# A change to a kernel

A Trainium2 kernel in Tile. Each change is traced through the code before it is run; then its result is given, and at the end why.

## The inputs

From the reference program:

~~~python
D_MODEL = 1024
BATCH = 1
SEQ = 256
DEPTH = 2
WINDOWS = (128, 512, 2048)
DILATIONS = (1, 4, 16)
N_GROUPS = 3
HEADS_PER_GROUP = 8
HEAD_DIM = 128
N_ATTN_HEADS = N_GROUPS * HEADS_PER_GROUP
ATTN_OUT_WIDTH = HEADS_PER_GROUP * HEAD_DIM
QKV_WIDTH = N_GROUPS * 3 * HEADS_PER_GROUP * HEAD_DIM
NUM_BUCKETS = 32
MAX_DISTANCE = 2048
LRU_WIDTH = D_MODEL
LRU_BLOCKS = 4
LRU_BLOCK_WIDTH = LRU_WIDTH // LRU_BLOCKS
LRU_CONV_WIDTH = 4
LRU_C = 8.0
D_FF = 3 * D_MODEL
FFN_CONV_WIDTH = 3
RMS_EPS = 1e-6
NEG_INF = -1e30
N_ATTN_LAYERS = (DEPTH + 1) // 2
N_LRU_LAYERS = DEPTH // 2
DEPTH_2 = 1
CTX_LEN = 256
GRID_W = 64
N_HEADS_GDN = 4
N_HEADS_RET = 4
W_GDN = N_HEADS_GDN * HEAD_DIM
W_RET = N_HEADS_RET * HEAD_DIM
MIX_WIDTH = W_GDN + W_RET
IN_COLS = 4 * W_GDN + 4 * N_HEADS_GDN + 4 * W_RET
CONV_K = 5
CHUNK = 64
D_FF_2 = ((8 * D_MODEL + 3 * 256 - 1) // (3 * 256)) * 256
ROPE_THETA = 10000.0
ROPE_SEQ_PAIRS = 16
ROPE_ROW_PAIRS = 24
ROPE_COL_PAIRS = 24
NORM_EPS = 1e-6
def setup_inputs(seed=0):
    out = dict(first_inputs(seed))
    for name, value in second_inputs(seed + 1).items():
        if name != "x":
            out[name + "_2"] = value
    return out
def setup_inputs(seed=0):
    import zlib
    import numpy as np
    out = dict(_drawn_inputs(seed))
    spreads = {}
    factors = {'lru_ga_b': 8.0,
     'lru_gx_b': 8.0,
     'ada_b_2': 3.05,
     'norm_mix_g_2': 3.425,
     'norm_ffn_g_2': 3.069,
     'gdn_a_log_2': 3.271,
     'gdn_norm_g_2': 8.0,
     'ret_norm_g_2': 6.952}
    for name, (base, spread) in spreads.items():
        noise = np.random.default_rng([zlib.crc32(name.encode()), seed]).standard_normal(out[name].shape)
        drawn = base * np.exp(spread * noise) if base else spread * noise
        out[name] = jnp.asarray(drawn.astype(out[name].dtype))
    for name, factor in factors.items():
        out[name] = (out[name] * factor).astype(out[name].dtype)
    return out
~~~

## The kernel

This version passes the check below. Parts that the changes do not touch are left out, as marked.

~~~python
from contextlib import ExitStack
import numpy as np
import concourse.bass as bass
# ... lines 4 to 9 stand in the diff
PSUM = bass.MemoryType.PSUM
DRAM = bass.MemoryType.DRAM
SEQ = 256
KT = 8
HEADS = 8
NH = 4
# ... lines 16 to 21 left out
SX = 32.0
# ... lines 23 to 27 left out
QSCALE = 128 ** -0.5
TS = (slice(0, 128), slice(128, 256))
# ... lines 30 to 45 left out
class K:
    def __init__(self, tc, ctx, d):
# ... lines 48 to 51 left out
        self.wf = pool("wf", 5)
        self.ws = pool("ws", 10)
        self.act = pool("act", 1)
        self.row = pool("row", 2)
        self.ps = pool("ps", 1, space=PSUM)
# ... lines 57 to 60 left out
        nc.sync.dma_start(self.vec, d["vec"])
        self.ident = self.const.tile([128, 128], F32, name="ident")
        nc.sync.dma_start(self.ident, d["ident"])
        self.one = self.const.tile([128, 1], F32, name="one")
# ... lines 65 to 73 stand in the diff
        while self.credit[name] > 0 and q:
            try:
                self.credit[name] -= next(q[0])
            except StopIteration:
                q.pop(0)
# ... lines 79 to 83 left out
        nc.scalar.activation(hi, src, AF.Copy, scale=scale)
        nc.vector.scalar_tensor_tensor(lo, src, scale, hi, op0=ALU.mult, op1=ALU.subtract)
# ... lines 86 to 89 left out
            f = self.wf.tile([128, CH], F32, name="wf")
            nc.sync.dma_start(f, src[:, c:c + CH])
            hi = self.ws.tile([128, CH], F16, name="wh")
# ... lines 93 to 97 left out
        f = self.wf.tile([128, CH], F32, name="wf")
# ... lines 99 to 102 left out
        (sh, sl), (mh, ml) = st, mv
        nc.tensor.matmul(acc, sh, mh, start=start, stop=False, skip_group_check=True)
        nc.tensor.matmul(acc, sh, ml, start=False, stop=False, skip_group_check=True)
        nc.tensor.matmul(acc, sl, mh, start=False, stop=stop, skip_group_check=True)
    def mm(self, acc, st, mv, start=True, stop=True):
        self.nc.tensor.matmul(acc, st, mv, start=start, stop=stop, skip_group_check=True)
    def tile_fm(self, acc, chunk, h, start=True):
# ... lines 110 to 112 left out
    def spread(self, col, out=None):
        n = col.shape[-1]
        bc = self.ps.tile([128, n, 128], F32, name="stat") if out is None else out
# ... lines 116 to 118 left out
    def rstd(self, st, n):
        nc = self.nc
        m = st.shape[-1]
        s = self.row.tile([128, 8], F32, name="std")
        nc.scalar.activation(s[:, :m], st, AF.Sqrt, scale=1.0 / n, bias=self.eps)
        r = self.row.tile([128, 8], F32, name="rstd")
        nc.vector.reciprocal(r[:, :m], s[:, :m])
        return r[:, :m]
    def sumsq(self, src, scale=1.0):
# ... lines 128 to 134 stand in the diff
            yield st
    def pre_norm(self, gain, shift=None, src=None, dst=None):
        nc = self.nc
        src = self.x if src is None else src
        for st in self.sumsq(src if callable(src) else lambda k: src[:, k]):
            pass
        r = self.spread(self.rstd(st, 1024))
        if dst is None:
            dst = self.act.tile([128, 2, KT, SEQ], F16, name="h")
        hh, hl = dst[:, 0], dst[:, 1]
        for k in range(KT):
            t = self.row.tile([128, SEQ], F32, name="hn", bufs=3)
# ... lines 147 to 151 left out
    def lazy_norm(self, gain, shift=None):
        nc = self.nc
        h = self.act.tile([128, 2, KT, SEQ], F16, name="h")
        gs = self.row.tile([128, KT], F32, name="gs")
        nc.vector.tensor_scalar(gs, gain, SX, None, op0=ALU.mult)
# ... lines 157 to 165 left out
    def accs(self):
        return [self.ps.tile([128, 2, SEQ], F32, name=f"acc{i}") for i in range(4)]
    def post_norm(self, accs, gain, scale):
        nc = self.nc
        gs = self.row.tile([128, KT], F32, name="gs")
        nc.vector.tensor_scalar(gs, gain, scale, None, op0=ALU.mult)
# ... lines 172 to 182 left out
    def project_out(self, accs, src, mv, order=range(KT), fill=None):
# ... lines 184 to 192 left out
    def attention(self):
        nc, tc, d = self.nc, self.tc, self.d
        with ExitStack() as ctx:
            sb = ctx.enter_context(tc.tile_pool(name="at", bufs=2))
            one = ctx.enter_context(tc.tile_pool(name="at1", bufs=1))
            dr = ctx.enter_context(tc.tile_pool(name="atd", bufs=1, space=DRAM))
# ... lines 199 to 227 left out
    def bias_table(self, one, dr):
# ... lines 229 to 234 left out
        rows = dr.tile([24, 384], F32, name="rows")
# ... lines 236 to 242 left out
    def head_bias(self, sb, rows, h):
        tab = sb.tile([128, 3, 256], F32, name="tab")
        src = bass.AP(tensor=rows.tensor, offset=rows.offset + h * 384, ap=[[1, 128], [8 * 384, 3], [1, 256]])
# ... lines 246 to 248 left out
    def head(self, h, s, sb, hx, tab, vv, oh, ol):
# ... lines 250 to 264 left out
        sc = QSCALE / (SX * SX)
        a = slice(None)
        p0 = self.ps.tile([128, 3, 128], F32, name="acc0")
        for g in range(3):
            self.mm3(p0[:, g], pair(q, a, g, TS[0]), pair(k, a, g, TS[0]), g == 0, g == 2)
        nc.vector.scalar_tensor_tensor(lg0, p0, sc, rev(0, 3, 128), op0=ALU.mult, op1=ALU.add)
# ... lines 271 to 274 left out
        p2 = self.ps.tile([128, 256], F32, name="acc2")
# ... lines 276 to 278 left out
        for i, lg in enumerate((lg0, lg1)):
# ... lines 280 to 294 left out
        po = self.ps.tile([128, SEQ], F32, name="acc3")
# ... lines 296 to 300 left out
    def ffn(self, nff, src, h, evac, sp, accs, fill=0.0, tail=4):
# ... lines 302 to 320 left out
    def conv_ffn(self, layer):
        nc, tc, d = self.nc, self.tc, self.d
        with ExitStack() as ctx:
            sb = ctx.enter_context(tc.tile_pool(name="ff", bufs=2))
# ... lines 325 to 331 left out
            def evac(j, u):
                gv = sb.tile([128, 2, SEQ], F32, name="gv")
# ... lines 334 to 336 left out
                for s in range(2):
                    w = s * 24 + j
                    nc.scalar.activation(gv[:, s], u[:, s], AF.Identity, scale=cw[:, 2, w:w + 1],
                                         bias=cb[:, w:w + 1])
# ... lines 341 to 343 left out
                ge = sb.tile([128, SEQ], F32, name="ge")
# ... lines 345 to 368 left out
    def lru(self):
        nc, tc, d = self.nc, self.tc, self.d
        with ExitStack() as ctx:
            sb = ctx.enter_context(tc.tile_pool(name="lr", bufs=2))
            one = ctx.enter_context(tc.tile_pool(name="lr1", bufs=1))
# ... lines 374 to 387 left out
            ge = one.tile([128, KT, SEQ], F32, name="lge")
# ... lines 389 to 404 left out
            for half in range(2):
                us, qs = [], []
                for m in range(half * 4, half * 4 + 4):
# ... lines 408 to 413 left out
                    for w in range(2):
# ... lines 415 to 420 left out
                        th.append(t)
                    u = sb.tile([128, SEQ], F32, name="lu", bufs=4)
                    nc.scalar.activation(u, th[0], AF.Tanh, scale=m2[:, m:m + 1], bias=m2[:, m:m + 1])
                    nc.vector.scalar_tensor_tensor(hs[:, m], th[1], 1.0, xb[:, m], op0=ALU.add, op1=ALU.mult)
                    rc = sb.tile([128, SEQ], F32, name="rc")
                    nc.vector.tensor_scalar(rc, u, 1.0, None, op0=ALU.add)
                    nc.vector.reciprocal(rc, rc)
# ... lines 428 to 435 stand in the diff
                    u, q = us[i], qs[i]
                    nc.scalar.activation(q, q, AF.Sqrt)
                    nc.vector.tensor_tensor(q, q, hs[:, m], op=ALU.mult)
                    nc.vector.tensor_tensor_scan(hs[:, m], u, q, 0.0, op0=ALU.mult, op1=ALU.add)
                    nc.vector.tensor_tensor(hs[:, m], hs[:, m], ge[:, m], op=ALU.mult)
# ... lines 441 to 452 left out
        raw = self.wf.tile([128, CH], F32, name="wf")
        nc.sync.dma_start(raw, self.d[name].to_broadcast([128, CH]))
        cs = pool.tile([128, CH], F32, name="s" + name)
        nc.scalar.activation(cs, raw, AF.Tanh, scale=0.5)
        nc.vector.scalar_tensor_tensor(cs, cs, 1.0, raw, op0=ALU.add, op1=ALU.mult)
        return cs
    def ada_blocks(self, blocks, pairs, pool):
        nc = self.nc
        junk = pool.tile([128, CH], F16, name="junk", bufs=1)
        for b in blocks:
            w = self.wf.tile([128, CH], F32, name="wf")
# ... lines 464 to 467 left out
            yield float(len(pairs))
        s = slice(blocks[0], blocks[-1] + 1)
        for _, dst in pairs:
            nc.vector.tensor_tensor(dst[:, s], dst[:, s], self.v("adab", blocks[0], len(blocks)), op=ALU.add)
    def setup2(self):
        nc, d, c = self.nc, self.d, self.const
        self.mod = c.tile([128, 48], F32, name="mod")
# ... lines 475 to 487 stand in the diff
        nc.vector.tensor_scalar(self.cw2, self.v("cw2").rearrange("p (a b) -> p a b", a=5), INV, None, op0=ALU.mult)
        self.coef = c.tile([128, 8], F32, name="coef")
        nc.scalar.activation(self.coef, self.v("alog"), AF.Exp)
        nc.vector.tensor_scalar(self.coef[:, 0:4], self.coef[:, 0:4], -1.0, None, op0=ALU.mult)
        self.lg = c.tile([128, 8], F32, name="lg")
        lp = self.log1p_exp(self.v("rdl"), 8)
        nc.vector.tensor_scalar(self.lg, self.v("rdl"), 0.0, None, op0=ALU.min)
        nc.vector.tensor_tensor(self.lg, self.lg, lp, op=ALU.subtract)
        self.S = c.tile([128, 8, 128], F32, name="S")
        self.R = c.tile([128, 2, NH, 128], F32, name="R")
    def group(self, name):
        src = self.d["w_in"][["q", "k", "v", "z", "rq", "rk", "rv", "rg"].index(name)]
        return self.weights(src[:, 0:2 * CH]) + self.weights(src[:, 2 * CH:])
# ... lines 501 to 508 stand in the diff
            o = (k % 2) * 512 + i * 128
            self.mm3(acc, pair(chunks[k // 2], slice(None), slice(o, o + 128)), pair(h, slice(None), k),
                     k == 0, k == KT - 1)
        return acc
    def group_tm(self, chunks, h, t):
        acc = self.bank([128, 512])
# ... lines 515 to 519 left out
    def conv_group(self, name, gi, h, norm, extra=1.0):
        nc = self.nc
        dst = self.s1.tile([128, NH, SEQ], F32, name="gk" if name == "k" else "gv")
        chunks = self.group(name)
        for i in range(NH):
            acc = self.group_fm(chunks, h, i)
            w = gi * 4 + i
            o = dst[:, i]
            nc.scalar.activation(o, acc, AF.Copy, scale=self.cw2[:, 2, w:w + 1])
            for s, j in ((slice(2, 256), slice(0, 254)), (slice(1, 256), slice(0, 255)),
                         (slice(0, 255), slice(1, 256)), (slice(0, 254), slice(2, 256))):
                tap = 2 + j.start - s.start
                nc.vector.scalar_tensor_tensor(o[:, s], acc[:, j], self.cw2[:, tap, w:w + 1], o[:, s],
                                               op0=ALU.mult, op1=ALU.add)
            th = self.row.tile([128, SEQ], F32, name="th")
            nc.scalar.activation(th, o, AF.Tanh, scale=0.5)
            nc.vector.scalar_tensor_tensor(o, th, 1.0, o, op0=ALU.add, op1=ALU.mult)
            yield 2.7
# ... lines 538 to 544 stand in the diff
            r = self.rstd(st, 4)
            yield 1.8
            for i in range(0, NH, 2):
                bc = self.spread(r[:, i * 2:i * 2 + 4], self.up.tile([128, 4, 128], F32, name="u"))
                nc.vector.scalar_tensor_tensor(dst[:, i:i + 2], dst[:, i:i + 2], 0.5 * extra,
                                               bc.rearrange("p (a b) -> p a b", a=2), op0=ALU.mult, op1=ALU.mult)
                yield 1.0
        return dst
    def token_major(self, src, name, scale=1.0):
        nc = self.nc
        dst = self.s2.tile([128, 2, NH, 128], F32, name="t" + name)
# ... lines 556 to 562 left out
    def gates(self, h):
# ... lines 564 to 572 left out
        beta = self.s1.tile([128, 2, 8], F32, name="beta")
        nc.scalar.activation(beta, p[:, :, 8:16], AF.Tanh, scale=0.5 * INV)
        nc.vector.tensor_scalar(beta, beta, 0.5, 0.5, op0=ALU.mult, op1=ALU.add)
        yield 1.6
        lp = self.log1p_exp(xa.rearrange("p a b -> p (a b)"), 16)
        gs = self.s1.tile([128, 2, 8], F32, name="gs")
        nc.vector.scalar_tensor_tensor(gs.rearrange("p a b -> p (a b)"), xa.rearrange("p a b -> p (a b)"), 0.0, lp,
                                       op0=ALU.max, op1=ALU.add)
        for t in range(2):
# ... lines 582 to 709 stand in the diff
            for dd in range(2):
                t = step if dd == 0 else 1 - step
                c = t * 2 + dd
                el, ek, sc = sm[:, c, 1, 4:8], sm[:, c, 2, 0:4], sm[:, c, 2, 4:8]
                S = self.S[:, dd * 4:dd * 4 + 4]
                zero = not lat and step == 0
                be = beta[:, t, dd * 4:dd * 4 + 4]
# ... lines 717 to 723 stand in the diff
                        self.mm(p[:, i], k[:, i, TS[t]], S[:, i], i == 0, True)
                    z = self.tmp()
                    for i in range(NH):
# ... lines 727 to 752 stand in the diff
                    if zero:
                        nc.scalar.activation(S, p, AF.Copy)
                    else:
# ... lines 756 to 762 stand in the diff
        pos = self.s0.tile([128, 2, 2], F32, name="rpos")
        nc.sync.dma_start(pos, self.d["rpos"])
        ch = self.group("rk")
# ... lines 766 to 773 left out
            a = self.s0.tile([128, NH, 128], F32, name="e1")
# ... lines 775 to 786 left out
        for dd in range(2):
            p = self.up.tile([128, NH, 128], F32, name="u")
            for t in range(2):
                e = self.s0.tile([128, 4], F32, name="rz")
                nc.vector.tensor_scalar(e, self.lg[:, dd * 4:dd * 4 + 4], pos[:, dd, t:t + 1], None, op0=ALU.mult)
                nc.scalar.activation(e, e, AF.Exp)
                kz = self.s0.tile([128, NH, 128], F32, name="z")
                nc.vector.tensor_tensor(kz, rk[:, t], b3(e), op=ALU.mult)
                for i in range(NH):
                    self.mm(p[:, i], kz[:, i], rv[:, t, i], t == 0 and i == 0, t == 1)
                yield 1.0
            nc.scalar.activation(self.R[:, dd], p, AF.Copy)
    def ret_tables(self):
        nc, s3 = self.nc, self.s3
        dist = s3.tile([128, 4, 384], F32, name="qe")
        nc.sync.dma_start(dist, self.d["dist"])
        self.rrow = s3.tile([128, 2, SEQ], F32, name="rrow")
        nc.sync.dma_start(self.rrow, self.d["rrow"])
        self.decay = s3.tile([128, NH, 384], F32, name="decay")
        for i in range(NH):
            e = [self.tmq().rearrange("p a b -> p (a b)")[:, 0:384] for _ in range(2)]
            for dd in range(2):
                nc.scalar.activation(e[dd], dist[:, dd], AF.Exp, scale=self.lg[:, dd * 4 + i:dd * 4 + i + 1])
                nc.gpsimd.tensor_tensor(e[dd], e[dd], dist[:, 2 + dd], op=ALU.mult)
            nc.gpsimd.tensor_tensor(self.decay[:, i], e[0], e[1], op=ALU.add)
            yield 0.1
    def rope_fm(self, name, h, scale):
        nc, side = self.nc, self.s3
        ch = self.group(name)
        dst = side.tile([128, NH, SEQ], F32, name="l" + name)
        if not hasattr(self, "ropel"):
            self.ropel = side.tile([128, 2, SEQ], F32, name="ropel")
            nc.sync.dma_start(self.ropel, self.d["rope_lat"])
        for i in range(NH):
            acc = self.group_fm(ch, h, i)
            sw = self.row.tile([128, SEQ], F32, name="hn", bufs=3)
            nc.scalar.activation(sw[0:64], acc[64:128], AF.Copy, scale=INV * scale)
            nc.scalar.activation(sw[64:128], acc[0:64], AF.Copy, scale=INV * scale)
            nc.vector.scalar_tensor_tensor(dst[:, i], acc, INV * scale, self.ropel[:, 0], op0=ALU.mult, op1=ALU.mult)
            nc.vector.tensor_tensor(sw, sw, self.ropel[:, 1], op=ALU.mult)
            nc.vector.tensor_tensor(dst[:, i], dst[:, i], sw, op=ALU.add)
            yield 2.7
        return dst
# ... lines 830 to 836 stand in the diff
            nc.vector.scalar_tensor_tensor(dst[:, i], dst[:, i], 1.0, acc, op0=ALU.add, op1=ALU.mult)
            yield 2.7
        return dst
    def retention(self, h, ys):
        nc, side = self.nc, self.s3
        rq = yield from self.rope_fm("rq", h, 1.0)
        rk = yield from self.rope_fm("rk", h, QSCALE)
        ch = self.group("rv")
        rv = side.tile([128, 2, NH, 128], F32, name="rv")
        for t in range(2):
            acc = self.group_tm(ch, h, t)
            nc.scalar.activation(rv[:, t], acc, AF.Copy, scale=INV)
            yield 5.2
        sg = yield from self.silu_group("rg", h)
        oc = self.s2.tile([128, NH, SEQ], F32, name="xt")
        for i in range(NH):
            s = self.bank([128, 2, SEQ])
            for t in range(2):
                self.mm(s[:, t], rk[:, i, TS[t]], rq[:, i], t == 0, True)
            pt = self.tmq().rearrange("p (t a) b -> p t (a b)", t=2)
            nc.vector.tensor_tensor(pt[:, 0], s[:, 0], self.decay[:, i, 128:384], op=ALU.mult)
            nc.vector.tensor_tensor(pt[:, 1], s[:, 1], self.decay[:, i, 0:256], op=ALU.mult)
            o = self.bank([128, SEQ])
# ... lines 860 to 879 stand in the diff
            nc.vector.scalar_tensor_tensor(oc[:, i], oc[:, i], self.hg[:, 1:2], sg[:, i], op0=ALU.mult, op1=ALU.mult)
            yield 0.9
        self.finish(st, oc, ys, 4)
        yield 2.0
    def finish(self, st, oc, ys, base):
# ... lines 885 to 891 left out
    def gdn_out(self, sz, ys):
        nc, side = self.nc, self.s3
        st = self.ps.tile([128, 8], F32, name="stat")
        oc = self.s2.tile([128, NH, SEQ], F32, name="y")
        for t in range(2):
            sq = self.tmp().rearrange("p a b -> p (a b)")
            nc.scalar.activation(sq, self.o[t].rearrange("p a b -> p (a b)"), AF.Square)
            for i in range(NH):
                c = i * 2 + t
                self.mm(st[:, c:c + 1], sq[:, i * 128:i * 128 + 128], self.one, t == 0 and i == 0, True)
            nc.vector.scalar_tensor_tensor(oc[:, :, TS[t]], self.o[t], self.hg[:, 0:1], sz[:, :, TS[t]],
                                           op0=ALU.mult, op1=ALU.mult)
        self.finish(st, oc, ys, 0)
    def lat_mod(self, shift, scale, gain, dst):
        nc = self.nc
        nc.vector.scalar_tensor_tensor(dst, scale, 1.0, gain, op0=ALU.add, op1=ALU.mult)
        return dst, shift
    def ctx_norm(self):
        nc = self.nc
        gs, sh = self.lat_mod(self.cmod[:, 0:8], self.cmod[:, 8:16], self.v("nmg"), self.cgs)
        hc = self.s1.tile([128, 2, KT, SEQ], F16, name="hc")
        def src(k):
# ... lines 914 to 916 left out
        self.pre_norm(gs, sh, src=src, dst=hc)
        self.hc = (hc[:, 0], hc[:, 1])
        yield 4.0
    def ctx_early(self):
        h = self.hc
        self.cb = yield from self.gates(h)
# ... lines 923 to 928 stand in the diff
                next(gen)
            except StopIteration as e:
                return e.value
    def first_block(self, todo):
        tc = self.tc
        if self.second:
            self.s1 = self.ctx.enter_context(tc.tile_pool(name="s1", bufs=1))
# ... lines 936 to 947 left out
        if self.second:
            self.s2 = self.ctx2.enter_context(tc.tile_pool(name="s2", bufs=1))
# ... lines 950 to 952 left out
        self.fill(1e9)
    def block2(self):
        nc, tc, d = self.nc, self.tc, self.d
        self.s3 = self.ctx2.enter_context(tc.tile_pool(name="s3", bufs=1))
        tables = self.ret_tables()
        gs, sh = self.lat_mod(self.mod[:, 0:8], self.mod[:, 8:16], self.v("nmg"), self.cgs)
# ... lines 959 to 975 stand in the diff
        self.gate_add(accs, self.mod[:, 16:24], INV)
        self.ctx2.close()
        with ExitStack() as ctx:
            sb = ctx.enter_context(tc.tile_pool(name="f2", bufs=2))
            self.ffp = ctx.enter_context(tc.tile_pool(name="f2p", bufs=6))
            gs, sh = self.lat_mod(self.mod[:, 24:32], self.mod[:, 32:40], self.v("nfg"), self.cgs)
# ... lines 982 to 999 left out
    def gate_add(self, accs, gate, scale):
        nc = self.nc
        gs = self.row.tile([128, KT], F32, name="gs")
        nc.vector.tensor_scalar(gs, gate, scale, None, op0=ALU.mult)
        for m in range(KT):
            nc.vector.scalar_tensor_tensor(self.x[:, m], accs[m // 2][:, m % 2], gs[:, m:m + 1], self.x[:, m],
                                           op0=ALU.mult, op1=ALU.add)
# ... lines 1007 to 1016 stand in the diff
    if k.second:
        k.setup2()
    k.first_block(todo)
    if k.second:
        k.block2()
    k.store(out)
def t5_bucket(dist):
    max_exact = 16
    dd = np.maximum(dist, 1).astype(np.float64)
# ... lines 1026 to 1035 left out
def constants():
# ... lines 1037 to 1039 left out
    for g in range(3):
        for u in range(384):
            dist = u - 127
            if dist >= 0 and dist % DILATIONS[g] == 0 and dist <= WINDOWS[g]:
                hot[t5_bucket(np.array(dist)), g, u] = 1.0
            else:
                hot[32, g, u] = -1e30
# ... lines 1047 to 1059 stand in the diff
    c["rope_lat"] = np.stack([np.concatenate([cos, cos], 1).T, np.concatenate([-sin, sin], 1).T], axis=1)
    cos, sin = rope_angles(i, np.zeros(256), np.zeros(256))
    t = np.stack([np.concatenate([cos, cos], 1), np.concatenate([sin, sin], 1)], axis=1)
    c["rope_ctx"] = t.reshape(2, 128, 2, 128).transpose(1, 0, 2, 3)
    c["rpos"] = np.stack([255 - i, i]).reshape(2, 2, 128).transpose(2, 0, 1)
    dist = np.arange(384)[None, :] - np.arange(128)[:, None] - 128
    c["dist"] = np.stack([np.maximum(dist, 0), np.maximum(-dist, 0), dist >= 0, dist <= 0], axis=1)
    c["rrow"] = np.broadcast_to(np.stack([i + 1, 256 - i])[None], (128, 2, 256))
    return c
def cols(a, n):
    return np.ascontiguousarray(np.asarray(a).reshape(-1, n, 128).transpose(2, 0, 1).reshape(128, -1))
def ktiles(w):
    k, n = w.shape
    return w.reshape(k // 128, 128, n).transpose(1, 0, 2)
def layout(i):
    i = {k: np.asarray(v) for k, v in i.items()}
    d = constants()
    d["x"] = ktiles(i["x"][0].T)
    d["ctx"] = ktiles(i["ctx_2"][0].T)
# ... lines 1079 to 1094 left out
    blocks = np.empty((4, 6, 128, 3072), np.float32)
# ... lines 1096 to 1132 left out
~~~

## The check

Each version is built for the chip and then run in the instruction-level simulator with its race detector on. The run must end, and the outputs must be finite and agree with the reference within bounds. A version can fail by a data race, a semaphore race, a deadlock, NaN or inf, wrong values, a read of memory that it has not written, or a refusal by the build. The simulator fills memory that was never written with NaN and refuses most reads of bytes that still belong to an earlier tile. Tile gives a tile its slot at its first write; tiles of one tag take their slots in the order in which the code first writes them, while other ready work may be reordered; a deadlock over slots is found when the kernel is built.

## Change 1, to the kernel above

~~~diff
--- before.py
+++ after.py
@@ -4,6 +4,7 @@
 from concourse import mybir
 F32 = mybir.dt.float32
 F16 = mybir.dt.float16
+BF16 = mybir.dt.bfloat16
 AF = mybir.ActivationFunctionType
 ALU = mybir.AluOpType
 AX = mybir.AxisListType
@@ -65,9 +66,9 @@
         nc.gpsimd.memset(self.one, 1.0)
         self.eps = self.const.tile([128, 1], F32, name="eps")
         nc.gpsimd.memset(self.eps, EPS)
-        self.fillers = {"main": [], "ada": []}
-        self.credit = {"main": 0.0, "ada": 0.0}
-        self.lat, self.turn = False, 0
+        self.fillers = {"main": [], "ada": [], "lat": []}
+        self.credit = {"main": 0.0, "ada": 0.0, "lat": 0.0}
+        self.lat, self.q_done, self.turn, self.gturn = False, False, 0, 0
     def fill(self, budget, name="main"):
         q = self.fillers[name]
         self.credit[name] = min(self.credit[name], 0.0) + budget
@@ -128,7 +129,7 @@
         nc = self.nc
         st = self.ps.tile([128, 2], F32, name="stat")
         for k in range(KT):
-            sq = self.row.tile([128, SEQ], F32, name="sq", bufs=4)
+            sq = self.row.tile([128, SEQ], F32, name="sq", bufs=3)
             nc.scalar.activation(sq, src(k), AF.Square, scale=scale)
             for t in range(2):
                 self.mm(st[:, t:t + 1], sq[:, TS[t]], self.one, k == 0 and t == 0, k == KT - 1)
@@ -428,8 +429,7 @@
                     q = sb.tile([128, SEQ], F32, name="lq", bufs=4)
                     nc.vector.scalar_tensor_tensor(q, u, 0.0, rc, op0=ALU.max, op1=ALU.mult)
                     nc.vector.tensor_tensor(q, q, rc, op=ALU.mult)
-                    nc.vector.tensor_scalar(u, u, -1.0, 1.0, op0=ALU.mult, op1=ALU.add)
-                    nc.vector.tensor_tensor(u, u, rc, op=ALU.mult)
+                    nc.vector.tensor_scalar(u, rc, 2.0, -1.0, op0=ALU.mult, op1=ALU.add)
                     us.append(u)
                     qs.append(q)
                 for i, m in enumerate(range(half * 4, half * 4 + 4)):
@@ -475,13 +475,19 @@
         self.cmod = c.tile([128, 16], F32, name="cmod")
         self.tri = c.tile([128, 2, 128], F32, name="tri")
         nc.sync.dma_start(self.tri, d["tri"])
-        self.masks = c.tile([128, 5, 128], F32, name="masks")
+        self.masks = c.tile([128, 4, 128], F32, name="masks")
+        self.maskb = c.tile([128, 2, 128], BF16, name="maskb")
+        self.identb = c.tile([128, 128], BF16, name="identb")
         self.cgs = c.tile([128, KT], F32, name="cgs")
         self.hg = c.tile([128, 2], F32, name="hg")
         nc.vector.tensor_scalar(self.hg, self.vec[:, VEC["gng"][0]:VEC["gng"][0] + 2], 0.5 * INV, None, op0=ALU.mult)
         nc.sync.dma_start(self.masks, d["masks"])
+        big = self.row.tile([128, SEQ], F32, name="sq", bufs=3)
+        nc.sync.dma_start(big, d["big"])
+        nc.scalar.activation(self.maskb, big.rearrange("p (a b) -> p a b", a=2), AF.Copy)
+        nc.scalar.activation(self.identb, self.ident, AF.Copy)
         self.wab = (c.tile([128, 128], F16, name="wabh"), c.tile([128, 128], F16, name="wabl"))
-        wab = self.row.tile([128, SEQ], F32, name="sq", bufs=4)[:, 0:128]
+        wab = self.row.tile([128, SEQ], F32, name="sq", bufs=3)[:, 0:128]
         nc.sync.dma_start(wab, d["w_ab"])
         self.split(self.wab[0], self.wab[1], wab, SW)
         self.cw2 = c.tile([128, 5, 12], F32, name="cw2")
@@ -501,8 +507,9 @@
     def bank(self, shape):
         if not self.lat:
             return self.up.tile(shape, F32, name="u")
-        self.turn ^= 1
-        return self.ps.tile(shape, F32, name=f"acc{2 + self.turn}")
+        self.turn += 1
+        n = self.turn % 2 + 2 if self.q_done else self.turn % 4
+        return self.ps.tile(shape, F32, name=f"acc{n}")
     def group_fm(self, chunks, h, i):
         acc = self.bank([128, SEQ])
         for k in range(KT):
@@ -538,7 +545,7 @@
         if norm:
             st = self.ps.tile([128, 8], F32, name="stat")
             for i in range(NH):
-                sq = self.row.tile([128, SEQ], F32, name="sq", bufs=4)
+                sq = self.row.tile([128, SEQ], F32, name="sq", bufs=3)
                 nc.scalar.activation(sq, dst[:, i], AF.Square)
                 for t in range(2):
                     self.mm(st[:, i * 2 + t:i * 2 + t + 1], sq[:, TS[t]], self.one, i == 0 and t == 0, True)
@@ -582,128 +589,164 @@
             nc.vector.tensor_tensor(gs[:, t], gs[:, t], self.coef, op=ALU.mult)
         return beta, gs
     def gb(self, shape=(128, NH, 128)):
-        if self.lat:
+        self.gturn += 1
+        if self.lat and self.gturn % 3:
             return self.up.tile(list(shape), F32, name="u")
         return self.ps.tile(list(shape), F32, name="g")
     def tmq(self):
         return self.s3.tile([128, NH, 128], F32, name="tmq", bufs=2)
     def tmp(self):
-        return self.s2.tile([128, NH, 128], F32, name="tmp", bufs=6)
-    def gdn(self, k, v, beta, gs, q=None):
+        return self.s2.tile([128, NH, 128], F32, name="tmp", bufs=5)
+    def scale_heads(self, dst, src, cols):
+        for i in range(NH):
+            self.nc.scalar.activation(dst[:, i], src[:, i], AF.Copy, scale=cols[:, i:i + 1])
+    def cumul(self, gs, t, dd, mask):
+        g = self.gb()
+        for i in range(NH):
+            self.mm(g[:, i], gs[:, t, dd * 4 + i:dd * 4 + i + 1].to_broadcast([128, 128]), self.tri[:, dd], i == 0, True)
+        return g, lambda: self.mm(g, self.identb, self.maskb[:, mask:mask + 1].to_broadcast([128, NH, 128]), False, True)
+    def decays(self, beta, gs):
+        nc = self.nc
+        sm = self.s2.tile([128, 4, 4, 8], F32, name="sm")
+        p = self.ps.tile([128, 4, 8], F32, name="stat")
+        for c in range(4):
+            t, dd = c // 2, c % 2
+            src = gs[:, t, dd * 4:dd * 4 + 4]
+            self.mm(p[:, c, 0:4], self.tri[:, dd], src, c == 0, True)
+            self.mm(p[:, c, 4:8], self.one.to_broadcast([128, 128]), src, False, True)
+        nc.vector.tensor_copy(sm[:, :, 0], p)
+        nc.vector.tensor_scalar(sm[:, :, 3, 0:4], sm[:, :, 0, 0:4], -1.0, None, op0=ALU.mult)
+        nc.vector.tensor_tensor(sm[:, :, 2, 0:4], sm[:, :, 0, 4:8], sm[:, :, 0, 0:4], op=ALU.subtract)
+        for dd in range(2):
+            sgn = 1.0 if dd == 0 else -1.0
+            e = lambda i, s: sm[:, dd::2, i, s]
+            nc.scalar.activation(e(2, slice(0, 4)), e(2, slice(0, 4)), AF.Exp, scale=sgn)
+            nc.scalar.activation(e(1, slice(0, 8)), e(0, slice(0, 8)), AF.Exp, scale=sgn)
+        nc.vector.tensor_scalar(sm[:, 0::2, 2, 4:8], sm[:, 0::2, 1, 0:4], -1.0, None, op0=ALU.mult)
+        nc.vector.scalar_tensor_tensor(sm[:, 1::2, 2, 4:8], sm[:, 1::2, 1, 0:4], -1.0, beta[:, :, 4:8],
+                                       op0=ALU.mult, op1=ALU.mult)
+        return sm
+    def blocks(self, ap, size, odd):
+        v = ap.rearrange("p n (g w b) -> p n g w b", w=2, b=size)
+        return v[:, :, :, odd]
+    def merge(self, u, sl, di, dt, zt, dd):
+        nc = self.nc
+        for lv, size in enumerate((16, 32, 64)):
+            last = size == 64
+            z = self.tmp() if last else zt[lv]
+            ze = self.blocks(z, size, 0)
+            p = self.gb((128, NH, 64))
+            for i in range(NH):
+                self.mm(p[:, i], u[:, sl.start + i], self.blocks(dt, size, 0)[:, i], i == 0, True)
+            mk = self.blocks(self.masks[:, 1 + lv:2 + lv], size, 0).to_broadcast([128, NH, 64 // size, size])
+            nc.vector.tensor_tensor(ze, p.rearrange("p n (g b) -> p n g b", b=size), mk, op=ALU.mult)
+            yield 1.0
+            if not last:
+                p = self.gb((128, 2, NH, 64))
+                for i in range(NH):
+                    self.mm(p[:, 0, i], di[:, i], ze[:, i], i == 0, True)
+                for i in range(NH):
+                    self.mm(p[:, 1, i], z[:, i], self.blocks(di, size, 1)[:, i], False, True)
+                for w, o in ((0, self.blocks(dt, size, 0)), (1, self.blocks(di, size, 1))):
+                    nc.vector.tensor_tensor(o, o, p[:, w].rearrange("p n (g b) -> p n g b", b=size), op=ALU.subtract)
+                yield 1.0
+                continue
+            nc.scalar.activation(u[:, sl], di if dd == 0 else dt, AF.Copy)
+            p = self.gb((128, NH, 64))
+            rows = slice(0, 64) if dd == 0 else slice(64, 128)
+            for i in range(NH):
+                if dd == 0:
+                    self.mm(p[0:64, i], z[:, i, 0:64], di[:, i, 64:128], i == 0, True)
+                else:
+                    self.mm(p[:, i], di[:, i], z[:, i, 0:64], i == 0, True)
+            o = u[rows, sl, 64:128] if dd == 0 else u[rows, sl, 0:64]
+            nc.vector.tensor_tensor(o, o, p[rows], op=ALU.subtract)
+            yield 1.0
+    def gdn(self, k, v, beta, gs, lat=False):
         nc, s2, d = self.nc, self.s2, self.d
-        lat = q is not None
         tk = yield from self.token_major(k, "k")
         tv = yield from self.token_major(v, "v", 0.5)
-        if lat:
-            q = yield from q()
-        b3 = lambda a: a.unsqueeze(2).to_broadcast([128, NH, 128])
-        m3 = lambda i: self.masks[:, i].unsqueeze(1).to_broadcast([128, NH, 128])
         u = s2.tile([128, 16, 128], F32, name="U")
         ud = s2.tile([128, 32, 32], F32, name="ud")
         nc.gpsimd.memset(ud, 0.0)
-        sm = s2.tile([128, 4, 4, 8], F32, name="sm")
+        zt = [s2.tile([128, NH, 128], F32, name=f"z{lv}") for lv in range(2)]
+        for z in zt:
+            nc.gpsimd.memset(z, 0.0)
+        sm = self.decays(beta, gs)
         if lat:
             qe = self.s3.tile([128, 4, NH, 128], F32, name="qe")
             pq = self.s3.tile([128, 4, NH, 128], F32, name="pq")
+        yield 1.0
         for t in range(2):
             kp = self.gb()
             for i in range(NH):
                 self.mm(kp[:, i], k[:, i, TS[t]], k[:, i, TS[t]], i == 0, True)
-            kk = self.tmp()
-            nc.scalar.activation(kk, kp, AF.Copy)
-            if lat:
-                kq = self.ps.tile([128, NH, 128], F32, name="g")
-                for i in range(NH):
-                    self.mm(kq[:, i], k[:, i, TS[t]], q[:, i, TS[t]], i == 0, True)
+            kb = [self.tmp(), self.tmp()]
+            for dd in range(2):
+                self.scale_heads(kb[dd], kp, beta[:, t, dd * 4:dd * 4 + 4])
             for dd in range(2):
                 c = t * 2 + dd
-                sgn = 1.0 if dd == 0 else -1.0
-                g = self.gb()
+                g, mask = self.cumul(gs, t, dd, 0)
+                if lat:
+                    nc.scalar.activation(qe[:, c], g, AF.Exp, scale=1.0 if dd == 0 else -1.0)
+                mask()
+                e1 = pq[:, c] if lat and dd == 0 else self.tmp()
                 for i in range(NH):
-                    self.mm(g[:, i], gs[:, t, dd * 4 + i:dd * 4 + i + 1].to_broadcast([128, 128]),
-                            self.tri[:, dd], i == 0, True)
-                dg = self.tmp()
-                gc = sm[:, c, 0, 0:4]
-                nc.vector.tensor_tensor(dg, g, self.ident.unsqueeze(1).to_broadcast([128, NH, 128]), op=ALU.mult)
-                nc.vector.reduce_sum(gc, dg, axis=AX.X)
-                e1 = self.tmp()
-                for i in range(NH):
-                    nc.vector.scalar_tensor_tensor(e1[:, i], g[:, i], gc[:, i:i + 1], self.masks[:, 0],
-                                                   op0=ALU.subtract, op1=ALU.add)
-                nc.scalar.activation(e1, e1, AF.Exp)
-                last = g[:, :, 127 if dd == 0 else 0]
-                eg, el, ek, sc = (sm[:, c, 1, 0:4], sm[:, c, 1, 4:8], sm[:, c, 2, 0:4], sm[:, c, 2, 4:8])
-                nc.vector.tensor_tensor(ek, last, gc, op=ALU.subtract)
-                nc.scalar.activation(ek, ek, AF.Exp, scale=sgn)
-                nc.scalar.activation(el, last, AF.Exp, scale=sgn)
-                nc.scalar.activation(eg, gc, AF.Exp, scale=sgn)
-                if dd == 0:
-                    nc.vector.tensor_scalar(sc, eg, -1.0, None, op0=ALU.mult)
-                else:
-                    nc.vector.scalar_tensor_tensor(sc, eg, -1.0, beta[:, t, 4:8], op0=ALU.mult, op1=ALU.mult)
-                for i in range(NH):
-                    nc.vector.scalar_tensor_tensor(u[:, c * 4 + i], kk[:, i], beta[:, t, dd * 4 + i:dd * 4 + i + 1],
-                                                   e1[:, i], op0=ALU.mult, op1=ALU.mult)
-                if lat:
-                    ge = self.tmp()
-                    nc.scalar.activation(ge, g, AF.Exp, scale=sgn)
-                    nc.gpsimd.tensor_tensor(qe[:, c], q[:, :, TS[t]], ge, op=ALU.mult)
-                    if dd == 1:
-                        e1 = self.tmp()
-                        for i in range(NH):
-                            nc.vector.scalar_tensor_tensor(e1[:, i], g[:, i], gc[:, i:i + 1], self.masks[:, 1],
-                                                           op0=ALU.subtract, op1=ALU.add)
-                        nc.scalar.activation(e1, e1, AF.Exp, scale=-1.0)
-                    nc.vector.tensor_tensor(pq[:, c], kq, e1, op=ALU.mult)
-                yield 2.0
-            yield 1.0
+                    nc.scalar.activation(e1[:, i], g[:, i], AF.Exp, bias=sm[:, c, 3, i:i + 1])
+                nc.vector.tensor_tensor(u[:, c * 4:c * 4 + 4], kb[dd], e1, op=ALU.mult)
+                if lat and dd == 1:
+                    g, mask = self.cumul(gs, t, dd, 1)
+                    mask()
+                    for i in range(NH):
+                        nc.scalar.activation(pq[:, c, i], g[:, i], AF.Exp, scale=-1.0, bias=sm[:, c, 0, i:i + 1])
+                yield 3.0
         for b in range(4):
             s = slice(b * 32, b * 32 + 32)
-            nc.scalar.activation(ud[s, :, 0:16], u[s, :, s].rearrange("p n f -> p f n"), AF.Copy)
+            src = u[s, :, s].rearrange("p n f -> p f n")
+            if b % 2:
+                nc.vector.tensor_copy(ud[s, :, 0:16], src)
+            else:
+                nc.scalar.activation(ud[s, :, 0:16], src, AF.Copy)
         flat = lambda a: a.rearrange("p a b -> p (a b)")
         xt = s2.tile([128, 32, 32], F32, name="xt")
         nc.vector.transpose(flat(xt), flat(ud))
         y = s2.tile([128, 32, 32], F32, name="y")
         nc.sync.dma_start(flat(y), d["eye"].to_broadcast([128, 1024]))
         yt = s2.tile([128, 32, 32], F32, name="ud")
-        for j in range(31):
-            r, n = 31 - j, j + 1
-            o = yt[:, 0:r, 0:n]
-            nc.vector.tensor_tensor(o, xt[:, j + 1:32, j:j + 1].to_broadcast([128, r, n]),
-                                    y[:, j:j + 1, 0:n].to_broadcast([128, r, n]), op=ALU.mult)
-            nc.vector.tensor_tensor(y[:, j + 1:32, 0:n], y[:, j + 1:32, 0:n], o, op=ALU.subtract)
-            if j % 8 == 7:
-                yield 0.5
+        def at(a, row, col, dims):
+            return bass.AP(tensor=a.tensor, offset=a.offset + row * 32 + col, ap=[a.ap[0], [528, 2]] + dims)
+        for j in range(15):
+            r, n = 15 - j, j + 1
+            o = at(yt, 0, 0, [[32, r], [1, n]])
+            low = at(y, j + 1, 0, [[32, r], [1, n]])
+            nc.vector.tensor_tensor(o, at(xt, j + 1, j, [[32, r], [0, n]]), at(y, j, 0, [[0, r], [1, n]]), op=ALU.mult)
+            nc.vector.tensor_tensor(low, low, o, op=ALU.subtract)
+        yield 6.0
         w = s2.tile([128, 32, 32], F32, name="xt")
         nc.vector.transpose(flat(w), flat(y))
         w2 = s2.tile([128, 32, 32], F32, name="ud")
         nc.vector.transpose(w2, y.rearrange("p a b -> p b a"))
-        yield 0.5
-        bd = self.masks[:, 4].rearrange("p (b f) -> p b f", b=4).unsqueeze(1).to_broadcast([128, NH, 4, 32])
+        bd = self.masks[:, 0].rearrange("p (b f) -> p b f", b=4).unsqueeze(1).to_broadcast([128, NH, 4, 32])
         for c in range(4):
-            dd = c % 2
             sl = slice(c * 4, c * 4 + 4)
             di, dt = self.tmp(), self.tmp()
             for o, src in ((di, w), (dt, w2)):
                 nc.vector.tensor_tensor(o.rearrange("p n (b f) -> p n b f", b=4), bd,
                                         src[:, :, sl].rearrange("p f n -> p n f").unsqueeze(2).to_broadcast([128, NH, 4, 32]),
                                         op=ALU.mult)
-            for lv in range(2):
-                z = self.tmp()
-                p = self.gb()
+            yield from self.merge(u, sl, di, dt, zt, c % 2)
+        if lat:
+            q = self.need_q()
+            for t in range(2):
+                kq = self.gb()
                 for i in range(NH):
-                    self.mm(p[:, i], u[:, c * 4 + i], dt[:, i], i == 0, True)
-                nc.vector.tensor_tensor(z, p, m3(2 + lv), op=ALU.mult)
-                yield 1.0
-                for o, left, right in ((dt, di, z), (di, z, di)):
-                    if lv == 1 and (o is di) != (dd == 0):
-                        continue
-                    p = self.gb()
-                    for i in range(NH):
-                        self.mm(p[:, i], left[:, i], right[:, i], i == 0, True)
-                    nc.vector.tensor_tensor(o if lv == 0 else u[:, sl], o, p, op=ALU.subtract)
-                    yield 1.0
-        if lat:
+                    self.mm(kq[:, i], k[:, i, TS[t]], q[:, i, TS[t]], i == 0, True)
+                for dd in range(2):
+                    c = t * 2 + dd
+                    nc.vector.tensor_tensor(pq[:, c], kq, pq[:, c], op=ALU.mult)
+                    nc.vector.tensor_tensor(qe[:, c], q[:, :, TS[t]], qe[:, c], op=ALU.mult)
+                yield 2.0
+            self.q_done = True
             self.o = [self.ps.tile([128, NH, 128], F32, name=f"acc{t}") for t in range(2)]
         first = {0: True, 1: True}
         for step in range(2):
@@ -717,7 +760,7 @@
                 base = tv[:, t]
                 if dd == 1:
                     base = self.tmp()
-                    nc.gpsimd.tensor_tensor(base, tv[:, t], b3(be), op=ALU.mult)
+                    self.scale_heads(base, tv[:, t], be)
                 if not zero:
                     p = self.gb()
                     for i in range(NH):
@@ -727,26 +770,25 @@
                         nc.vector.scalar_tensor_tensor(z[:, i], p[:, i], sc[:, i:i + 1], base[:, i],
                                                        op0=ALU.mult, op1=ALU.add)
                     base = z
-                    yield 1.0
+                    yield 2.0
                 p = self.gb()
                 for i in range(NH):
                     self.mm(p[:, i], u[:, c * 4 + i], base[:, i], i == 0, True)
                 vn = self.tmp()
                 if dd == 0:
-                    nc.vector.tensor_tensor(vn, p, b3(be), op=ALU.mult)
+                    nc.vector.tensor_tensor(vn, p, be.unsqueeze(2).to_broadcast([128, NH, 128]), op=ALU.mult)
                 else:
                     nc.scalar.activation(vn, p, AF.Copy)
-                yield 1.0
+                yield 1.5
                 if lat:
                     o = self.o[t]
                     for i in range(NH):
                         self.mm(o[:, i], S[:, i], qe[:, c, i], first[t] and i == 0, False)
                         self.mm(o[:, i], vn[:, i], pq[:, c, i], False, not first[t])
                     first[t] = False
-                    yield 2.0
                 if not (lat and step == 1):
                     kd = self.tmp()
-                    nc.gpsimd.tensor_tensor(kd, tk[:, t], b3(ek), op=ALU.mult)
+                    self.scale_heads(kd, tk[:, t], ek)
                     p = self.gb()
                     for i in range(NH):
                         self.mm(p[:, i], kd[:, i], vn[:, i], i == 0, True)
@@ -756,7 +798,7 @@
                         for i in range(NH):
                             nc.vector.scalar_tensor_tensor(S[:, i], S[:, i], el[:, i:i + 1], p[:, i],
                                                            op0=ALU.mult, op1=ALU.add)
-                    yield 1.0
+                    yield 1.5
     def ret_ctx(self, h):
         nc = self.nc
         b3 = lambda a: a.unsqueeze(2).to_broadcast([128, NH, 128])
@@ -830,7 +872,7 @@
     def silu_group(self, name, h):
         nc = self.nc
         ch = self.group(name)
-        dst = self.s3.tile([128, NH, SEQ], F32, name="srg" if name == "rg" else "lrk")
+        dst = self.s3.tile([128, NH, SEQ], F32, name="srg") if name == "rg" else self.s1.tile([128, NH, SEQ], F32, name="gv")
         for i in range(NH):
             acc = self.group_fm(ch, h, i)
             nc.scalar.activation(dst[:, i], acc, AF.Tanh, scale=0.5 * INV)
@@ -860,20 +902,18 @@
             for dd in range(2):
                 qx = self.row.tile([128, SEQ], F32, name="hn", bufs=3)
                 nc.scalar.activation(qx, self.rrow[:, dd], AF.Exp, scale=self.lg[:, dd * 4 + i:dd * 4 + i + 1])
-                nc.gpsimd.tensor_tensor(qx, qx, rq[:, i], op=ALU.mult)
+                nc.vector.tensor_tensor(qx, qx, rq[:, i], op=ALU.mult)
                 self.mm(o, self.R[:, dd, i], qx, dd == 0, False)
             for t in range(2):
                 self.mm(o, rv[:, t, i], pt[:, t], False, t == 1)
             nc.scalar.activation(oc[:, i], o, AF.Copy)
             yield 2.6
-        mean = side.tile([128, 128], F32, name="mean")
-        nc.gpsimd.memset(mean, 1.0 / 128)
         st = self.ps.tile([128, 8], F32, name="stat")
         for i in range(NH):
             p = self.bank([128, SEQ])
-            self.mm(p, mean, oc[:, i])
-            nc.vector.tensor_tensor(oc[:, i], oc[:, i], p, op=ALU.subtract)
-            sq = self.row.tile([128, SEQ], F32, name="sq", bufs=4)
+            self.mm(p, self.one.to_broadcast([128, 128]), oc[:, i])
+            nc.vector.scalar_tensor_tensor(oc[:, i], p, -1.0 / 128, oc[:, i], op0=ALU.mult, op1=ALU.add)
+            sq = self.row.tile([128, SEQ], F32, name="sq", bufs=3)
             nc.scalar.activation(sq, oc[:, i], AF.Square)
             for t in range(2):
                 self.mm(st[:, i * 2 + t:i * 2 + t + 1], sq[:, TS[t]], self.one, i == 0 and t == 0, True)
@@ -923,6 +963,10 @@
         self.ck = yield from self.conv_group("k", 1, h, True)
         yield from self.ret_ctx(h)
         self.cv = yield from self.conv_group("v", 2, h, False)
+    def need_q(self):
+        while self.q is None:
+            self.fill(1.0, "lat")
+        return self.q
     def run(self, gen):
         while True:
             try:
@@ -959,17 +1003,27 @@
         h = self.pre_norm(gs, sh)
         yt = self.s1.tile([128, 2, KT, SEQ], F16, name="hc")
         ys = (yt[:, 0], yt[:, 1])
+        self.lat = True
         beta, gv = self.run(self.gates(h))
         k = self.run(self.conv_group("k", 1, h, True))
         v = self.run(self.conv_group("v", 2, h, False))
-        self.run(tables)
-        self.lat = True
-        g = self.gdn(k, v, beta, gv, q=lambda: self.conv_group("q", 0, h, True, QSCALE))
-        self.run(g)
-        r = self.retention(h, ys)
-        self.run(r)
-        sz = self.run(self.silu_group("z", h))
-        self.gdn_out(sz, ys)
+        self.q = None
+        def others():
+            self.q = yield from self.conv_group("q", 0, h, True, QSCALE)
+            yield from tables
+            yield from self.retention(h, ys)
+        def z():
+            self.sz = yield from self.silu_group("z", h)
+        self.fillers["lat"] += [others()]
+        for cost in self.gdn(k, v, beta, gv, lat=True):
+            if self.q_done and self.fillers["lat"] and len(self.fillers["lat"]) == 1 and not self.zq:
+                self.fillers["lat"].append(z())
+                self.zq = True
+            self.fill(self.wrate * cost, "lat")
+        if not self.zq:
+            self.fillers["lat"].append(z())
+        self.fill(1e9, "lat")
+        self.gdn_out(self.sz, ys)
         self.lat = False
         accs = self.accs()
         self.project_out(accs, d["w_o2"], lambda k: (ys[0][:, k], ys[1][:, k]), order=(4, 5, 6, 7, 0, 1, 2, 3))
@@ -1007,10 +1061,10 @@
     def store(self, out):
         self.nc.sync.dma_start(out, self.x)
 ORDER = ("attn", "ffn0", "lru", "ffn1", "all")
-def body(tc, ctx, d, out, stop="all", start=None, rate=2.0, gap=11.0):
+def body(tc, ctx, d, out, stop="all", start=None, rate=3.0, gap=11.0, wrate=1.2):
     k = K(tc, ctx, d)
     k.ctx = ctx
-    k.rate, k.gap = rate, gap
+    k.rate, k.gap, k.wrate, k.zq = rate, gap, wrate, False
     todo = ORDER[ORDER.index(start) + 1 if start else 0:ORDER.index(stop) + 1]
     k.second = "all" in todo
     k.ctx2 = ctx.enter_context(ExitStack())
@@ -1047,13 +1101,11 @@
     c["hot"] = hot
     p, f = np.arange(128)[:, None], np.arange(128)[None, :]
     c["tri"] = np.stack([p <= f, p >= f], axis=1).astype(np.float32)
-    masks = np.zeros((128, 5, 128), np.float32)
-    masks[:, 0] = np.where(f >= p, 0.0, -1e30)
-    masks[:, 1] = np.where(p >= f, 0.0, 1e30)
-    masks[:, 2] = (p // 32 % 2 == 1) & (f // 32 == p // 32 - 1)
-    masks[:, 3] = (p >= 64) & (f < 64)
-    masks[:, 4] = p // 32 == f // 32
-    c["masks"] = masks
+    c["big"] = np.concatenate([np.where(f >= p, 0.0, -1e30), np.where(p >= f, 0.0, 1e30)], axis=1)
+    masks = [p // 32 == f // 32]
+    for n in (16, 32, 64):
+        masks.append((p // n % 2 == 1) & (f // n == p // n - 1))
+    c["masks"] = np.stack(masks, axis=1)
     c["eye"] = np.eye(32, dtype=np.float32).reshape(1, 1024)
     i = np.arange(256)
     cos, sin = rope_angles(np.full(256, 256.0), i // 64, i % 64)
~~~

### Trace

1. Hunks in order.
- BF16 name; a "lat" filler queue and credit; `q_done`, `gturn`.
- Row tag "sq" goes from bufs 4 to 3 everywhere.
- LRU: `u = 2*rc - 1`.
- `masks` [128,4,128]; new bf16 `maskb`, `identb`; `big` staged in "sq".
- `bank`: acc0..3 by `turn % 4`, or acc2/acc3 once `q_done`.
- `gb`: in lat, "u" twice then "g". "tmp" bufs 6 to 5.
- New `scale_heads`, `cumul`, `decays`, `blocks`, `merge`; `gdn` rewritten with `zt`, a 16-wide solve and a late q.
- `silu_group("z")` moves to s1 tag "gv".
- `retention`: `qx` on VectorE, `mean` replaced by `one`.
- `block2`: q, tables and retention become a filler interleaved with `gdn`.
- `body` rates; constants `big` and four masks.

2. LRU. Before, u became (1-u)/(1+u), with rc = 1/(1+u). Now it is 2rc-1 = (1-u)/(1+u). Equal, and `q` has read the old u first. Closed.

3. `decays`. gc[m] = sum tri[p,m]·src[p] matches column f of the old g. The all-ones stationary gives the total, which was `last`. One start at c == 0 clears the bank's bits; the other seven column groups overwrite. Slot 3 holds -gc, slot 2 total-gc and then its exponential in place, slot 1 the exponentials of slot 0; slot 0 stays raw for the dd=1 bias. dd=1 needs exp(-g+gc), which is `scale=-1.0, bias=sm[:, c, 0, i:i+1]`. Closed.

4. `cumul`. Does the mask add or overwrite? The four matmuls set the bits of all 512 columns and `mask()` has start False, so it adds. The Trainium skill's PSUM page says a matmul without first_mm accumulates where the bit is set, and that a synchronised read in the middle of a group is allowed. So the exp into `qe` before `mask()` is sound. -1e30 in bf16 stays finite and exp gives 0.

5. 16-wide solve. `[528, 2]` is 16·32+16, the second diagonal block. j=0: r=15, n=1; j=7: r=8, n=8; j=14: r=1, n=15. `yt` is read just where it was written. `y` comes from the full eye, so its off-diagonal 16-blocks remain 0. Last element: 528+15·32+14 = 1022 < 1024. Closed.

6. `merge`. Size 16: u^T·dt on even columns, masked by `masks[1]` (p//16 odd, f//16 one less). `zt` odd columns are zero by memset, so z^T·di is valid. The [128,2,4,64] product fills 2 KiB, one bank. Both products are traced before either subtraction. Size 64: dd=0 subtracts in rows 0:64, columns 64:128; dd=1 in rows 64:128, columns 0:64. The last z is read only in 0:64, where it was written. Three "tmp" tiles live at once against five slots. Closed.

7. Tag "gv" (s1). v is in it while filler q also wants it. q's first write waits for the `token_major(v)` reads. q meanwhile holds only acc banks and weights, while token_major's omitted lines cannot be checked for acc use. z enters only after `q_done`, past q's last reads. No cycle seen here.

8. Tag "qe" (s3, one slot). `qe = self.s3.tile(...name="qe")` in `gdn`, and `dist = s3.tile([128, 4, 384], F32, name="qe")` in `ret_tables`. Formerly `self.run(tables)` finished before `gdn`. Which is written first now? The generator is lazy, so the dist DMA is issued only after q's conv_group: 4·2.7 + 1.8 + 2·1.0 = 14.6 units. Let T be the yields of the two `token_major` calls (lines omitted). Before qe's first write the filler budget is 1.2·(T+1). dist comes first only if T > 11.17. Other stages give a scale: a whole 24-matmul `group_fm` stage is charged 2.7 and four matmuls with an evacuation 1.0. Two calls over two t with four heads each suggest about 4. Thus qe takes the slot first, and dist waits for qe's last reader.

9. Who reads qe last? `self.mm(o[:, i], S[:, i], qe[:, c, i], ...)` at step 1, into `self.o`, tags acc0 and acc1. Those tiles are made after `q_done = True`.

10. Does retention reach a head before `q_done`? Filler cost before head 0: 14.6 q, 0.4 tables, 10.8 rq, 10.8 rk, 10.4 rv, 10.8 rg = 57.8. gdn yields before `q_done`: T + 1 + 12 + 6 + 24 + 4 = T + 47. Times 1.2 this is 56.4 + 1.2T. Head 0 is traced before `q_done` when T > 1.17. With T = 4 the budget is 61.2; head 0 raises the cost to 60.4, so head 1 is traced too.

11. Banks of those heads. Turns after block2's start: k 4, v 4, q 4, rq 4, rk 4, rv 2, rg 4 = 26, if gates and token_major call `bank` never. Head 0: s has turn 27, acc3; o has turn 28, acc0. Head 1: turns 29 and 30, acc1 and acc2. Any constant offset still leaves the two heads covering all four tags.

12. The cycle. Head 0's o takes acc0 through `self.mm(o, self.R[:, dd, i], qx, dd == 0, False)` and ends only after `self.mm(o, rv[:, t, i], pt[:, t], ...)`. pt multiplies by `self.decay`, which needs exp of `dist`. dist needs the slot of qe. qe is released after matmuls into `self.o[0]`, tag acc0. That tile is first written after head 0's o in code order, so it waits for o's release. Acc0 waits for decay, decay for dist, dist for qe, qe for acc0. Independent work may be reordered, but no order breaks this, since one tag keeps its code order.

13. Tag "xt": retention's `oc` against `w`. w's last read is traced at gdn cost T+37, budget 44.4+1.2T, below 57.8 while T < 11.17. So oc comes after w's reads; no second cycle.

14. Space: `zt` +4096, tmp -2048, sq -1024, masks -512, maskb +512, identb +256, mean -512, so +768 bytes. The total cannot be formed.

15. Weighing. Arithmetic, masks and PSUM flags close. The slot cycle of steps 8 to 12 exists for T roughly between 1.2 and 11.2, a range that holds any plausible charge for the omitted `token_major`; two traced heads are certain only above about 3.4. It is found when the kernel is built, ahead of any numeric check. The forecast is a deadlock over the "qe" and acc slots.

Verdict before the run: it deadlocks (chance of passing: 25 in 100).

### Result

The version deadlocked.

~~~text
DeadlockException: Deadlock detected!
Tile qe_12367 (needed by I-12368, InstDMACopy from kernel.py::844) is waiting for a slot of tag 'qe' (without tag= or offset=, a tile's tag is its name) of pool 's3' (bufs=1); all of that tag's slots are held by qe_12133.
Tile wh_13656 (needed by I-13658, InstActivation from kernel.py::85) is waiting for a slot of tag 'wh' (without tag= or offset=, a tile's tag is its name) of pool 'ws' (bufs=10); all of that tag's slots are held by wh_13409, wh_13415, wh_13421, wh_13427, wh_13620, wh_13626, wh_13632, wh_13638, wh_13644, wh_13650.
Tile acc3_13210 (needed by I-13211, InstMatmult from kernel.py::109) is waiting for a slot of tag 'acc3' (without tag= or offset=, a tile's tag is its name) of pool 'ps' (bufs=1); all of that tag's slots are held by acc3_13180.
Tile acc0_13198 (needed by I-13235, InstMatmult from kernel.py::109) is waiting for a slot of tag 'acc0' (without tag= or offset=, a tile's tag is its name) of pool 'ps' (bufs=1); all of that tag's slots are held by acc0_13186.
Tile hn_13301 (needed by I-13302, InstActivation from kernel.py::904) is waiting for a slot of tag 'hn' (without tag= or offset=, a tile's tag is its name) of pool 'row' (bufs=3); all of that tag's slots are held by hn_13264, hn_13268, hn_13297.
Tile acc2_13263 (needed by I-13267, InstMatmult from kernel.py::109) is waiting for a slot of tag 'acc2' (without tag= or offset=, a tile's tag is its name) of pool 'ps' (bufs=1); all of that tag's slots are held by acc2_13216.
Tile wf_13979 (needed by I-13980, InstDMACopy from kernel.py::92) is waiting for a slot of tag 'wf' (without tag= or offset=, a tile's tag is its name) of pool 'wf' (bufs=5); all of that tag's slots are held by wf_13654, wf_13660, wf_13962, wf_13967, wf_13973.
If the tiles on a line above must be live at the same time, raise bufs= for their tag or give some of them another tag.
  line 1180, in kernel: with _tile.TileContext(nc) as tc, ExitStack() as ctx:
~~~

## Trying a fix

Steps 8 to 12 found this fault. Tile qe_12367, first written by a DMA, is ret_tables' `dist`; gdn's qe_12133 holds the only "qe" slot in s3. The acc0, acc3 and "hn" lines are its consequences. A repair must trace the tables before gdn, which needs no extra space.

~~~diff
--- before.py
+++ after.py
@@ -1008,8 +1008,8 @@
         k = self.run(self.conv_group("k", 1, h, True))
         v = self.run(self.conv_group("v", 2, h, False))
+        self.run(tables)
         self.q = None
         def others():
             self.q = yield from self.conv_group("q", 0, h, True, QSCALE)
-            yield from tables
             yield from self.retention(h, ys)
         def z():
~~~

`dist` now takes the "qe" slot first, and its readers need only "tmq" tiles, `self.lg` and `self.decay`, none of which waits for gdn. Its release lets gdn write `qe`, and retention finds `decay` ready. No tile is added, and the filler order shifts by only 0.4 units. The late q, the interleaved retention and the new solve stay. The risk is a second slot cycle or a numeric fault that the build error hid, perhaps in left-out lines. Chance of passing: 83 in 100.

The patched version passed the check.

The passing run bears out the cause: tracing the tables before `gdn` cures the fault for the check. It does not show how close the left-out `token_major` yields come to another collision, and the patched version was not run on a chip. The try's "must trace the tables before gdn" is false: a tag of its own for `dist` would break the cycle too, once its 6144 bytes per partition were freed elsewhere. The patch gives up interleaving the tables with `gdn`. The try also counts the acc0 line among the consequences, but that line is a link of the cycle itself: acc0_13198 is `self.o[0]`, waiting for head 0's o, acc0_13186.

## Why change 1 failed

The rule that decides is the one stated under "The check": tiles of one tag are first written in the order in which the code writes them. With a single slot, the later tile waits for the earlier one's last reader. Before the change, `self.run(tables)` stood ahead of `gdn`, so every read of `dist` was traced before the first write of `qe`, and no release depended on retention.

On a chip. The build stops while the instructions are being ordered, so no program exists and nothing reaches a chip.

The trace in hindsight. The forecast was right, by the real cause. Steps 8, 9 and 12 decided it, with what steps 10 and 11 say of head 0. False is step 10's "head 1 is traced too" (before `q_done`), and with it step 11's "the two heads covering all four tags": turns 29 and 30 after `q_done` give acc3 and acc2, which fits acc3_13210, numbered after acc0_13198, and acc2_13216. One head before `q_done` means 57.8 < 56.4 + 1.2T <= 60.4, so T is likely between 1.17 and 3.33, not the guessed 4. The sums 57.8, T + 47, 26 turns and +768 bytes recount correctly. T rested on the omitted `token_major` lines, as did step 7. Step 13 found no second cycle over `xt`; the message has no `xt` line, and the patched version passes with that sharing kept.

To carry over. When a generator that once ran to its end is interleaved with another, list every tag both use, those with the fewest slots first, and redo their first-write order. Then check whether the earlier tile's release needs, directly or through a second shared tag such as a PSUM accumulator, anything computed from the later tile.
